# A change to a kernel

A Trainium2 kernel in Tile. Each change is traced through the code before it is run; then its result is given, and at the end why.

## The inputs

From the reference program:

~~~python
D_MODEL = 1024
BATCH = 1
SEQ = 256
DEPTH = 2
HEAD_DIM = 64
N_Q_HEADS = 8
N_KV_HEADS = 2
GROUP = N_Q_HEADS // N_KV_HEADS
WINDOW = 128
ATTN_BLOCK = WINDOW
Q_WIDTH = N_Q_HEADS * HEAD_DIM
KV_WIDTH = N_KV_HEADS * HEAD_DIM
NUM_BUCKETS = 32
MAX_DISTANCE = 128
CONV_CHANNELS = D_MODEL // 2
CONV_WIDTH = 31
EVEN_IN = Q_WIDTH + 2 * KV_WIDTH + 2 * CONV_CHANNELS
EVEN_CAT = Q_WIDTH + CONV_CHANNELS
LRU_WIDTH = D_MODEL
LRU_HEADS = 8
LRU_BLOCK = LRU_WIDTH // LRU_HEADS
LRU_CONV_WIDTH = 4
RG_LRU_C = 8.0
D_FF = 2816
RMS_EPS = 1e-6
LN_EPS = 1e-5
NEG_INF = -1e30
N_EVEN = (DEPTH + 1) // 2
N_ODD = DEPTH // 2
CHUNK = 64
Q_BLOCK = 128
SB_HEADS = 4
MLA_HEADS = 8
MLA_Q_RANK = 256
MLA_KV_RANK = 128
MLA_NOPE = 64
MLA_ROPE = 32
MLA_V = 64
ROPE_THETA = 10000.0
CK_HEADS = 4
CK_LEFT_CHUNKS = 8
REL_CLIP = 128
D_SB = SB_HEADS * HEAD_DIM
D_MLA = MLA_HEADS * MLA_V
D_CK = CK_HEADS * HEAD_DIM
D_MIX = D_SB + D_MLA + D_CK
IN_COLS = sum(IN_SIZES)
N_EXPERTS = 8
TOP_K = 2
def setup_inputs(seed=0):
    out = dict(first_inputs(seed))
    for name, value in second_inputs(seed + 1).items():
        if name != "x":
            out[name + "_2"] = value
    return out
def setup_inputs(seed=0):
    import zlib
    import numpy as np
    out = dict(_drawn_inputs(seed))
    spreads = {}
    factors = {'norm_ffn1': 2.808,
     'norm_mix': 2.686,
     'norm_ffn2': 3.775,
     'attn_sinks': 5.114,
     'conv_ln_g': 3.293,
     'conv_ln_b': 3.085,
     'gate_a_b': 8.0,
     'gate_x_b': 8.0,
     'mla_q_norm_2': 3.516,
     'mla_q_qknorm_2': 3.322,
     'mla_k_qknorm_2': 3.283,
     'ck_q_qknorm_2': 3.94,
     'ck_k_qknorm_2': 6.697}
    for name, (base, spread) in spreads.items():
        noise = np.random.default_rng([zlib.crc32(name.encode()), seed]).standard_normal(out[name].shape)
        drawn = base * np.exp(spread * noise) if base else spread * noise
        out[name] = jnp.asarray(drawn.astype(out[name].dtype))
    for name, factor in factors.items():
        out[name] = (out[name] * factor).astype(out[name].dtype)
    return out
~~~

## The kernel

This version passes the check below. Parts that the changes do not touch are left out, as marked.

~~~python
from contextlib import ExitStack
import numpy as np
import concourse.bass as bass
import concourse.tile as tile
from concourse import mybir
F32 = mybir.dt.float32
F32R = mybir.dt.float32r
I32 = mybir.dt.int32
AF = mybir.ActivationFunctionType
OP = mybir.AluOpType
AX = mybir.AxisListType
D = 1024
# ... lines 13 to 48 left out
ROW = {"f10": 0, "f11": 1, "mx0": 2, "mx1": 3, "f20": 4, "f21": 5, "fin": 6, "go0": 7, "go1": 8, "cq0": 9, "cq1": 10}
COLS = {}
def _cols(parts):
    at = 0
    out = []
    for nm, v in parts:
# ... lines 55 to 57 left out
    return np.concatenate(out, axis=1)
def _tap(w):
    return w.T.reshape(-1, 128, w.shape[0]).transpose(1, 0, 2).reshape(128, -1)
def pack(inp):
    a = {}
    a["x"] = inp["x"][0]
    for nm, f, l in FFNS:
        a[nm] = _pack_ffn(inp[f + "_wg"][l], inp[f + "_wu"][l], inp[f + "_wd"][l])
    w = inp["even_w_in"][0]
    q = w[:, :512].reshape(D, 2, 4, 64).transpose(0, 2, 1, 3).reshape(D, 512)
    w = np.concatenate([w[:, 768:1024], w[:, 1280:1536], w[:, 1024:1280], w[:, 1536:1792], q, w[:, 512:768]], axis=1)
# ... lines 69 to 71 left out
    a["sinks"] = inp["attn_sinks"]
    w = inp["odd_w_in"][0]
    w = np.concatenate([w[:, 1024:], w[:, :1024]], axis=1)
    a["ow_in"] = _pack_in(w, [(c * 512, c * 512 + 512) for c in range(4)])
    g = np.stack([inp["gate_a_w"][0], inp["gate_x_w"][0]])
    a["ogate"] = g.transpose(2, 0, 1, 3).reshape(-1)
    a["ow_out"] = _pack_out(inp["odd_w_out"][0])
    z96 = lambda v: np.concatenate([v, np.zeros(32, v.dtype)])[:, None]
# ... lines 80 to 86 left out
    for l in range(2):
        parts += [
            (f"qk_q{l}", z96(inp["mla_q_qknorm_2"][l])), (f"qk_k{l}", z96(inp["mla_k_qknorm_2"][l])),
            (f"ck_q{l}", np.tile(inp["ck_q_qknorm_2"][l], 2)[:, None]),
            (f"ck_k{l}", np.tile(inp["ck_k_qknorm_2"][l], 2)[:, None]),
        ]
    parts.append(("ada_b", inp["ada_b_2"].reshape(96, 128).T))
    parts.append(("ng", np.stack([inp["norm_mix_2"], inp["norm_ffn_2"]], axis=1).reshape(32, 128).T))
    r = inp["moe_router_2"][0]
    parts.append(("router", r.reshape(8, 128, 8).transpose(1, 0, 2).reshape(128, 64)))
    a["cols"] = _cols(parts)
    pad = lambda *v: np.concatenate([*v, np.zeros(D - sum(len(t) for t in v), np.float32)])[None]
    a["rows"] = np.concatenate(
        [inp["norm_ffn1"], inp["norm_mix"], inp["norm_ffn2"], inp["norm_final"][None], inp["group_out_norm_2"],
         pad(inp["mla_q_norm_2"][0], inp["mla_kv_norm_2"][0]), pad(inp["mla_q_norm_2"][1], inp["mla_kv_norm_2"][1])])
    w = inp["ada_w_2"].reshape(2, 4, 2, 128, 6, D).transpose(0, 4, 1, 3, 2, 5)
    a["ada_w"] = w.reshape(-1)
    cut = np.cumsum([0, 256, 256, 256, 256, 128, 32, 256, 256, 256])
# ... lines 105 to 111 stand in the diff
        a[f"w_q{l}"] = _blk(w, 0, 2, 0, 768)
        w = inp["w_kv_up_2"][l].reshape(128, 8, 2, 64).transpose(0, 2, 1, 3).reshape(128, 1024)
        a[f"w_kv{l}"] = _blk(w, 0, 1, 0, 1024)
        a[f"w_out{l}"] = _pack_out(inp["w_out_2"][l])
    b = inp["ck_rel_bias_2"][:, [0, 2, 1, 3], ::-1]
    a["ck_b"] = b.reshape(8, 257)
    a["dense"] = _pack_ffn(inp["ffn_w_gate_2"][0], inp["ffn_w_up_2"][0], inp["ffn_w_down_2"][0])
    a["moe"] = np.stack([_pack_ffn(inp["moe_w_gate_2"][0, e], inp["moe_w_up_2"][0, e], inp["moe_w_down_2"][0, e])
                         for e in range(8)])
    a["pos"] = inp["positions_2"].reshape(2, 128).T
    p = np.arange(128)
    e = np.arange(8)
    c = np.zeros((128, 1064), np.float32)
    c[:, 0:128] = p[:, None] == p[None]
    c[:, 128:256] = p[:, None] == 127 - p[None]
    c[:, 256:384] = p[:, None] < p[None]
    c[:, 384:512] = -(p[:, None] >= p[None]).astype(np.float32)
    c[:, 512:640] = np.where(p[:, None] < p[None], 0, NEG)
    c[:, 640:768] = p[None] + 1
    c[:, 768:800] = np.tile((10000.0 ** (-np.arange(0, 32, 2) / 32)).astype(np.float32), 2)[None]
# ... lines 132 to 135 left out
    dist = 255 - np.arange(384)
    d = np.clip(dist, 0, 127)
    big = np.minimum(16 + np.floor(np.log(np.maximum(d, 16) / 16) / np.log(8) * 16), 31)
    bucket = np.where(d < 16, d, big)
    ok = (dist >= 0) & (dist < 128)
    o = np.zeros((33, 384), np.float32)
    o[:32] = (np.arange(32)[:, None] == bucket[None]) & ok[None]
    o[32] = np.where(ok, 0, NEG)
# ... lines 144 to 146 left out
class K:
    def __init__(self, ctx, tc, A, out, dbg=None):
        self.tc, self.nc, self.A, self.out, self.dbg = tc, tc.nc, A, out, dbg or {}
        e = ctx.enter_context
        self.cst = e(tc.tile_pool(name="cst", bufs=1))
        self.raw_p = e(tc.tile_pool(name="raw", bufs=4))
# ... lines 153 to 156 left out
        self.ps = e(tc.tile_pool(name="ps", bufs=4, space=bass.MemoryType.PSUM))
# ... lines 158 to 161 left out
    def slot(self, i, shape, dt=F32):
        self.n += 1
        return self.slots.tile(shape, dt, tag=f"s{i}", name=f"s{i}_{self.n}", padded_shape=None)
    def small(self, tag, n, dt=F32, bufs=2):
        return self.sm_p.tile([128, n], dt, tag=tag, name=tag, bufs=bufs)
    def mm(self, n=512, tag="mm"):
        return self.ps.tile([128, n], F32, tag=tag, name=tag, padded_shape=[128, 512])
    def act(self, out, in_, func, **kw):
        return self.nc.scalar.activation(out=out, in_=in_, func=func, **kw)
    def tt(self, out, in0, in1, op):
        return self.nc.vector.tensor_tensor(out=out, in0=in0, in1=in1, op=op)
    def ts(self, out, in0, s1, s2=None, op0=OP.mult, op1=OP.add):
        if s2 is None:
            return self.nc.vector.tensor_scalar(out=out, in0=in0, scalar1=s1, scalar2=None, op0=op0)
        return self.nc.vector.tensor_scalar(out=out, in0=in0, scalar1=s1, scalar2=s2, op0=op0, op1=op1)
    def stt(self, out, in0, s, in1, op0, op1):
        return self.nc.vector.scalar_tensor_tensor(out=out, in0=in0, scalar=s, in1=in1, op0=op0, op1=op1)
    def setup(self):
# ... lines 180 to 183 left out
        self.ident = self.cst.tile([128, 128], F32, name="ident")
# ... lines 185 to 190 left out
        self.mhalf = self.cst.tile([128, 16], F32, name="mhalf")
# ... lines 192 to 200 left out
        self.upper = c[:, 128:256]
        self.negtri = c[:, 256:384]
        self.negmask = c[:, 384:512]
        self.iota = c[:, 512:640]
        self.inv = c[:, 640:672]
        self.um = c[0:1, 672:800]
        self.vm = c[0:1, 800:864]
        self.before = c[:, 864:928].rearrange("p (e j) -> p e j", e=8)
# ... lines 209 to 219 left out
        self.sinks = (sk[:, 0:8], sk[:, 8:16])
    def col(self, name, i=None, j=None):
        at, n = COLS[name]
        i, j = (0, n) if i is None else (i, i + 1 if j is None else j)
        return self.cols_t[:, at + i:at + j]
    def piece(self, src, off, nk, n, split=True):
        nc = self.nc
        raw = self.raw_p.tile([128, 2048], F32, tag="raw", name="raw")
# ... lines 228 to 231 left out
        per = max(1, 1024 // n)
# ... lines 233 to 247 left out
        mm = self.nc.tensor.matmul
# ... lines 249 to 254 left out
    def mm3_groups(self, out, xs, groups, c0, n, first, last):
        k = 0
        for gi, g in enumerate(groups):
            self.mm3(out, xs[k:k + len(g)], [(h[:, c0:c0 + n], l[:, c0:c0 + n]) for h, l in g],
                     first and gi == 0, last and gi == len(groups) - 1)
            k += len(g)
    def rstd(self, ss, n, eps, tag="r"):
        y = self.small(tag + "y", n)
        v = self.small(tag + "v", n)
        if n <= 16:
            self.nc.gpsimd.tensor_scalar(out=v, in0=ss, scalar1=eps, scalar2=None, op0=OP.add)
            self.nc.gpsimd.tensor_tensor(out=y, in0=v, in1=self.mhalf[:, :n], op=OP.pow)
        else:
            self.rstd_into(v, y, self.small(tag + "t", n), ss, 1.0, eps)
        return y
# ... lines 270 to 272 left out
        for _ in range(3):
# ... lines 274 to 292 left out
    def bcast_row(self, out, src, off, n, engine=None):
        (engine or self.nc.gpsimd).dma_start(out=out, in_=bass.AP(tensor=src.tensor, offset=src.offset + off, ap=[[0, 128], [1, n]]))
    def gain_row(self, name, i, n=D, engine=None):
        t = self.slot(i, [128, n])
        self.bcast_row(t, self.A["rows"], ROW[name] * D, n, engine)
        return t
    def split_T(self, xT, t, src, groups=(0, 1)):
        h, l = xT
        for g in groups:
# ... lines 302 to 305 left out
            pv = p.rearrange("p (k n) -> p k n", k=4)
# ... lines 307 to 319 left out
    def ffn(self, src, base, xk, tiles, finish, side=None, packed=None, tick=None, ext=()):
        nc = self.nc
        off = [base]
# ... lines 323 to 338 left out
        acc = {(t, h): self.mm(512, "acc") for t in tiles for h in range(2)}
# ... lines 340 to 360 left out
        def up_chunk(c):
# ... lines 362 to 371 left out
            banks = {}
            for j in range(2):
                ps = [nxt(4, n), nxt(4, n)] if n == 512 else [nxt(8, n)]
# ... lines 375 to 386 left out
        def trans_chunk(c):
            c0, n = CHUNKS[c]
            par = c % 2
            for i, t in enumerate(tiles):
                p = self.mm()
                if t == packed:
# ... lines 393 to 396 left out
                    sv = p[:, :m * 64].rearrange("p (k n) -> p k n", k=m)
# ... lines 398 to 442 left out
    def fmajor(self, out, xT, groups, c0, n=128):
        mm = self.nc.tensor.matmul
        todo = []
        k0 = 0
        for g in groups:
            for i, (h, l) in enumerate(g):
                todo.append((h[:, c0:c0 + n], xT[0][:, k0 + i, :]))
                todo.append((h[:, c0:c0 + n], xT[1][:, k0 + i, :]))
            for i, (h, l) in enumerate(g):
                todo.append((l[:, c0:c0 + n], xT[0][:, k0 + i, :]))
            k0 += len(g)
        for j, (a, b) in enumerate(todo):
            mm(out=out, lhsT=a, rhs=b, start=j == 0, stop=j == len(todo) - 1)
    def tmajor(self, out, xT, t, groups, c0, n):
        xs = [tuple(v[:, k, t * 128:(t + 1) * 128] for v in xT) for k in range(8)]
        self.mm3_groups(out, xs, groups, c0, n, True, True)
    def in_block(self, src, off, n):
        nk = 4 if n > 256 else 8
        out = []
        for k0 in range(0, 8, nk):
            out += self.piece(src, off, nk, n)
            off += 128 * nk * n
        return out, off
    def out_proj(self, src, xT, finish, halves=False):
        acc = {(t, h): self.mm(512, "acc") for t in range(2) for h in range(2)}
        off = 0
        ws = {}
        for kg in range(2):
            for h in range(2):
                ws[kg, h] = self.piece(src, off, 4, 512)
                off += 128 * 2048
        def go(t, kg, h):
            self.mm3_groups(acc[t, h], [tuple(v[:, kg * 4 + k, t * 128:(t + 1) * 128] for v in xT) for k in range(4)],
                            ws[kg, h], 0, 512, kg == 0, kg == 1)
        if halves:
            for t in range(2):
                for h in range(2):
                    go(t, 0, h)
        for t in range(2):
            for kg in range(1 if halves else 0, 2):
                for h in range(2):
                    go(t, kg, h)
            finish(t, [acc[t, 0], acc[t, 1]])
# ... lines 486 to 492 stand in the diff
            nh = len(heads)
            nm = self.small("nm", nh, bufs=4)
# ... lines 495 to 513 stand in the diff
        nb = len(order) * nk
        for b0 in range(0, nb, 4):
            pt = self.mm()
            n = min(4, nb - b0)
            for b in range(n):
                nc.tensor.transpose(pt[:, b * 128:(b + 1) * 128], p_sb[:, (b0 + b) * 128:(b0 + b + 1) * 128], self.ident)
            if (b0 // 4) % 2 == 0:
                self.act(pt_sb[:, b0 * 128:(b0 + n) * 128], pt[:, :n * 128], AF.Copy)
            else:
                nc.vector.tensor_copy(out=pt_sb[:, b0 * 128:(b0 + n) * 128], in_=pt[:, :n * 128])
        for i, hd in enumerate(order):
            for kb in range(nk):
                nc.tensor.matmul(out=o[:, hd * 64:(hd + 1) * 64],
                                 lhsT=pt_sb[:, (i * nk + kb) * 128:(i * nk + kb + 1) * 128],
                                 rhs=values(kb, hd), start=kb == 0, stop=kb == nk - 1)
    def even_mixer(self, xT, finish):
        nc, A = self.nc, self.A
        src = A["ew_in"]
        oh = self.slot(5, [33, 384 + 8 + 384])
        nc.gpsimd.dma_start(out=oh[:, 0:384], in_=A["oneh"])
        nc.gpsimd.dma_start(out=oh[0:32, 384:392], in_=A["relb"])
# ... lines 535 to 540 left out
        bias = self.slot(5, [128, 8, 256])
        nc.gpsimd.dma_start(out=bias, in_=bass.AP(tensor=rd.tensor, offset=rd.offset, ap=[[1, 128], [384, 8], [1, 256]]))
        sinks = self.sinks
# ... lines 544 to 547 left out
        qT = qkv[:, 0:1024].rearrange("p (m n) -> p m n", m=4)
        kT = qkv[:, 1024:1280]
        v = qkv[:, 1280:1536].rearrange("p (t n) -> p t n", t=2)
        off = 0
        for b in range(2):
            wa, off = self.in_block(src, off, 512)
# ... lines 554 to 560 left out
        wq, off = self.in_block(src, off, 512)
        pq = [self.mm() for _ in range(2)]
# ... lines 563 to 566 left out
        wkv, off = self.in_block(src, off, 256)
        pk = self.mm(256)
        self.fmajor(pk, xT, wkv, 0)
        self.act(kT, pk, AF.Copy)
        pv = self.mm(256)
# ... lines 572 to 581 left out
        pr = self.slot(6, [128, 2048])
        pt = self.slot(7, [128, 2048])
        osb = self.slot(0, [128, 2, 512])
        for t in range(2):
            nk = t + 1
            hb = 4 // nk
            banks = []
            for h0 in range(0, 8, hb):
                j = h0 // 4
                b = self.mm(512, "acc")
                view = b[:, :hb * nk * 128].rearrange("p (h k) -> p h k", h=hb)
                nc.tensor.matmul(out=view, lhsT=self.flip, rhs=bias[:, h0:h0 + hb, 256 - nk * 128:256],
                                 start=True, stop=False)
                for i in range(hb):
                    hd = h0 + i
# ... lines 597 to 599 left out
            rinv = self.small("rinv", 8)
# ... lines 601 to 625 left out
        sv = self.mm(256)
# ... lines 627 to 636 left out
    def decay(self):
# ... lines 638 to 641 left out
        s2 = self.small("l2", 8, bufs=1)
        c8 = self.small("c8", 16, bufs=1)
        self.pin(self.act(u, lam, AF.Abs))
        self.act(u, u, AF.Exp, scale=-1.0)
        self.pin(self.ts(s, u, 2.0, op0=OP.add))
# ... lines 647 to 658 left out
    def odd_mixer(self, xT, finish):
        nc, A = self.nc, self.A
        src = A["ow_in"]
# ... lines 662 to 669 left out
        off = 0
        for blk in range(2):
            w, off = self.in_block(src, off, 512)
# ... lines 673 to 685 left out
        for g, bn, dst in ((0, "ga_b", r), (1, "gx_b", ig)):
# ... lines 687 to 697 left out
        for blk in range(2):
            w, off = self.in_block(src, off, 512)
# ... lines 700 to 719 left out
    def ada(self):
        nc, A = self.nc, self.A
        cs = self.cst.tile([128, 8], F32, name="cs")
        self.act(cs, self.col("c"), AF.Silu)
        self.mod_d = self.dr.tile([96, 128], F32, name="mod")
        for l in range(2):
            mc = self.small("modc", 48, bufs=1)
            for s in range(6):
                acc = self.slot(11, [128, D])
                for pc in range(4):
                    raw = self.piece(A["ada_w"], ((l * 6 + s) * 4 + pc) * 128 * 2048, 1, 2048, split=False)
                    for i in range(2):
                        k = 2 * pc + i
                        src = raw[:, i * D:(i + 1) * D]
# ... lines 734 to 755 left out
    def mod_row(self, l, s, i):
        t = self.slot(i, [128, D])
        self.bcast_row(t, self.mod_d, (l * 6 + s) * D, D)
        return t
    def norm_mod(self, t, shift, gain, xT, src=None, r=None, both=None):
        r = self.stat_rstd() if r is None else r
        src = self.x[t] if src is None else src
# ... lines 763 to 782 left out
    def final_norm_mod(self, t, shift, gain, xT):
        nc, ss = self.nc, self.ss
# ... lines 785 to 794 left out
    def rope_tables(self):
        nc = self.nc
        pi = self.small("posi", 2, I32, bufs=1)
        nc.gpsimd.dma_start(out=pi, in_=self.A["pos"])
        pf = self.small("posf", 2, bufs=1)
        self.pin(nc.vector.tensor_copy(out=pf, in_=pi))
        two_pi = 2 * np.pi
        c1 = 6.28125
        c2 = float(np.float32(np.floor((two_pi - c1) * 2.0 ** 20) / 2.0 ** 20))
        c3 = float(np.float32(two_pi - c1 - c2))
# ... lines 805 to 809 left out
        for t in range(2):
            self.ts(av[:, t], self.inv, pf[:, t:t + 1])
        magic = 1.5 * 2.0 ** 23
        for which, quarter in ((0, 0.0), (1, 0.25)):
            self.ts(k, ang, 1.0 / two_pi, quarter)
            self.ts(k, k, magic, magic, OP.add, OP.subtract)
            r = self.sc[:, which].rearrange("p t n -> p (t n)")
            self.stt(r, k, -c1, ang, OP.mult, OP.add)
            self.stt(r, k, -c2, r, OP.mult, OP.add)
            self.stt(r, k, -c3, r, OP.mult, OP.add)
            if which:
                self.ts(r, r, float(np.float32(np.pi / 2)), op0=OP.add)
            self.ts(r, r, 3.1415925, -3.1415925, OP.min, OP.max)
            self.act(r, r, AF.Sin)
        self.ts(self.sc[:, 0, :, 0:16], self.sc[:, 0, :, 0:16], -1.0)
    def rope(self, out, src, t, nh, tmp):
        cos = self.sc[:, 1, t][:, None, :].to_broadcast([128, nh, 32])
        s0 = self.sc[:, 0, t, 0:16][:, None, :].to_broadcast([128, nh, 16])
        s1 = self.sc[:, 0, t, 16:32][:, None, :].to_broadcast([128, nh, 16])
        self.tt(tmp[:, :, 0:16], src[:, :, 16:32], s0, OP.mult)
        self.tt(tmp[:, :, 16:32], src[:, :, 0:16], s1, OP.mult)
        self.tt(out, src, cos, OP.mult)
        self.tt(out, out, tmp, OP.add)
    def mixer(self, l, xT, finish):
# ... lines 834 to 839 stand in the diff
        rd = self.dr.tile([4, 384], F32, name=f"ckd{l}")
        nc.gpsimd.dma_start(out=rd, in_=rt[0:4, :])
        cb = self.slot(8, [128, 4, 256])
        nc.gpsimd.dma_start(out=cb, in_=bass.AP(tensor=rd.tensor, offset=rd.offset, ap=[[1, 128], [384, 4], [1, 256]]))
        nc.vector.memset(cb[64:128, :, 192:256], NEG)
        nrow = self.slot(6, [128, 384])
        self.bcast_row(nrow, A["rows"], ROW[f"cq{l}"] * D, 384)
        pre = self.slot(2, [128, 2, 960])
# ... lines 848 to 947 stand in the diff
                view = b[:, :2 * nk * 128].rearrange("p (h k) -> p h k", h=2)
                mm(out=view, lhsT=self.flip, rhs=cb[:, 2 * j:2 * j + 2, 256 - nk * 128:256], start=True, stop=False)
                for i in range(2):
                    mm(out=view[:, i], lhsT=tT[64 * j:64 * j + 64, i, t * 128:(t + 1) * 128],
                       rhs=tT[64 * j:64 * j + 64, 2 + i, 0:nk * 128], start=False, stop=i == 1)
                banks.append((view, [2 * j, 2 * j + 1]))
            rinv = self.small("rinv4", 4)
            ob = self.mm(256)
            self.softmax_av(nk, banks, ppt[:, 0], ppt[:, 1],
                            lambda kb, pl: vv[:, kb, 768 + (2 * (pl % 2) + pl // 2) * 64:768 + (2 * (pl % 2) + pl // 2) * 64 + 64],
                            ob, rinv)
# ... lines 959 to 1042 stand in the diff
        rr = self.small("rtr", 128, F32R, bufs=1).rearrange("p (k e) -> p k e", k=8)
        self.pin(self.act(rr[:, :, 0:8], rt, AF.Copy))
        self.tt(rr[:, :, 8:16], rt, rr[:, :, 0:8].bitcast(F32), OP.subtract)
        self.rr = rr
        self.lg = self.small("lg", 16, bufs=1).rearrange("p (t e) -> p t e", t=2)
    def logits(self, t, xT):
        mm = self.nc.tensor.matmul
        p = self.mm(128)
        for k in range(8):
            for a in range(2):
                mm(out=p[0:16, :], lhsT=self.rr[:, k], rhs=xT[a][:, k, t * 128:(t + 1) * 128],
                   start=k == 0 and a == 0, stop=k == 7 and a == 1)
        s = self.small("lgT", 128, bufs=1)
        self.act(s[0:16, :], p[0:16, :], AF.Copy)
        q = self.mm(8)
        mm(out=q, lhsT=s[0:16, :], rhs=self.fold[0:16, :], start=True, stop=True)
        self.nc.vector.tensor_copy(out=self.lg[:, t], in_=q)
    def moe(self, h, res):
        nc, A = self.nc, self.A
        mm = nc.tensor.matmul
        self.in_moe = True
        lg = self.lg
        def sm(tag, n=16):
            return self.small(tag, n, bufs=1).rearrange("p (t e) -> p t e", t=2)
        b4 = lambda v: v[:, :, None, :].to_broadcast([128, 2, 8, 8])
        e4 = lambda v: v[:, :, :, None].to_broadcast([128, 2, 8, 8])
# ... lines 1069 to 1073 left out
        self.tt(c2, c2, self.before[:, None].to_broadcast([128, 2, 8, 8]), OP.mult)
        sel = sm("sel")
        nc.vector.tensor_reduce(out=sel, in_=tmp8[:, 0:256].rearrange("p (t e j) -> p t e j", t=2, e=8), axis=AX.X, op=OP.add)
        self.ts(sel, sel, 1.5, op0=OP.is_lt)
        pp = self.mm(24)
        sel_f = sel.rearrange("p t e -> p (t e)")
        mm(out=pp[:, 0:16], lhsT=self.upper, rhs=sel_f, start=True, stop=False)
        mm(out=pp[:, 8:16], lhsT=self.ones, rhs=sel[:, 0], start=False, stop=True)
        pos = sm("pos")
        self.stt(pos, pp[:, 0:16].rearrange("p (t e) -> p t e", t=2), 1.0, sel, OP.add, OP.mult)
        mm(out=pp[:, 16:24], lhsT=self.ones, rhs=sel[:, 0], start=True, stop=False)
        mm(out=pp[:, 16:24], lhsT=self.ones, rhs=sel[:, 1], start=False, stop=True)
# ... lines 1086 to 1097 left out
        def gather(s, nb, tab, got):
            m, one, oneT = tab
            eT = self.slot(s % 2, [128, 2, 8, 128], F32R)
            pk = m[:, 1024:2048].rearrange("p (k n) -> p k n", k=8) if nb == 2 else None
            for b in range(nb):
                w = 64 if b else 128
                for g in range(2):
                    for a in range(2):
# ... lines 1106 to 1111 left out
                        pv = p[:, 0:4 * w].rearrange("p (k n) -> p k n", k=4)
                        dst = pk[:, g * 4:g * 4 + 4, a * 64:a * 64 + 64] if b else eT[:, a, g * 4:g * 4 + 4, :]
# ... lines 1114 to 1142 left out
        for _ in range(5):
# ... lines 1144 to 1190 left out
        self.ts(place, place, 128.0, op0=OP.add)
        self.tt(pov, pos, place[:, None, :].to_broadcast([128, 2, 8]), OP.subtract)
        y = self.slot(9, [128, 2, D])
        def expert(src, nb, first, got, tick=None, g2=None):
# ... lines 1195 to 1252 left out
        def store():
            for t in range(2):
                for hh in range(2):
                    sl = slice(hh * 512, (hh + 1) * 512)
# ... lines 1257 to 1259 left out
        with self.tc.If(flag > 128):
            now = self.small("now", 8, bufs=1)
            nc.vector.memset(now, 0.0)
            pc = self.small("pc", 4, bufs=1)
            tmp = sm("ovt")
            hot = self.small("hot", 8, bufs=1)
            with self.tc.For_i(0, 8, 1) as e:
                self.tt(hot, self.iota8, now, OP.is_equal)
                for a, v in ((0, pov), (1, gate)):
                    self.tt(tmp, v, hot[:, None, :].to_broadcast([128, 2, 8]), OP.mult)
                    nc.vector.tensor_reduce(out=pc[:, 2 * a:2 * a + 2], in_=tmp, axis=AX.X, op=OP.add)
                self.ts(now, now, 1.0, op0=OP.add)
                src = A["moe"][bass.ds(e, 1)].rearrange("a n -> (a n)")
                got = rest(make(0, 1, [pc[:, t:t + 1] for t in range(2)], lambda: [pc[:, 2 + t:3 + t] for t in range(2)]))
                expert(src, 1, False, got, None, g2)
            store()
def emit(tc, A, out, dbg=None):
    with ExitStack() as ctx:
        k = K(ctx, tc, A, out, dbg)
        ada = k.ada()
        late = {("f10", 1): k.setup_cols, ("f10", 2): k.rope_tables, ("f10", 3): k.decay, ("f21", 4): k.route_w}
        seq = [("f10", "a0_ffn1"), ("mx0", "a0_mix"), ("f20", "a0_ffn2"), ("f11", "a1_ffn1"), ("mx1", "a1_mix"),
               ("f21", "a1_ffn2"), ("b0", "b0_mix"), ("d0", "b0_ffn"), ("b1", "b1_mix"), ("e1", "b1_ffn")]
        def prep(name):
            st = {"h": [None, None]}
            mod = {"b0": (0, 0), "d0": (0, 3), "b1": (1, 0), "e1": (1, 3)}.get(name)
            def rows():
# ... lines 1287 to 1293 stand in the diff
                st["xT"] = k.new_xT()
                if name == "e1":
                    st["both"] = k.slot(11, [128, 2, D])
            def stat(t, h):
                if "g" not in st:
                    rows()
                k.stat(t, h, st.get("fin"))
            def norm(t):
                if name == "b0":
                    k.final_norm_mod(t, st["sh"], st["g"], st["xT"])
                elif mod:
                    st["h"][t] = k.norm_mod(t, st["sh"], st["g"], st["xT"], both=st.get("both"))
                else:
                    k.norm_row(t, st["g"], st["xT"])
                if name == "e1":
                    k.logits(t, st["xT"])
                    if t == 0:
                        st["h"][0] = k.keep_parts(0, st["h"][0])
            return st, stat, norm
        st, stat, norm = prep("f10")
# ... lines 1314 to 1317 left out
        for i, (nm, dn) in enumerate(seq):
            xT, h = st["xT"], st["h"]
            if nm == "e1":
                k.moe(h, lambda: k.mod_row(1, 5, 8))
                break
            st, stat, norm = prep(seq[i + 1][0])
            rows = {}
            xk = lambda t, k, xT=xT: tuple(v[:, k, t * 128:(t + 1) * 128] for v in xT)
            def fin(t, acc, nm=nm, stat=stat, norm=norm, dn=dn, rows=rows):
                if nm[0] in "bd" and not rows:
                    rows["g"] = k.mod_row(int(nm[1]), 2 if nm[0] == "b" else 5, 9)
                for h in range(2):
                    if nm[0] in "bd":
# ... lines 1331 to 1372 left out
~~~

## The check

Each version is built for the chip and then run in the instruction-level simulator with its race detector on. The run must end, and the outputs must be finite and agree with the reference within bounds. A version can fail by a data race, a semaphore race, a deadlock, NaN or inf, wrong values, a read of memory that it has not written, or a refusal by the build. The simulator fills memory that was never written with NaN and refuses most reads of bytes that still belong to an earlier tile. Tile gives a tile its slot at its first write; tiles of one tag take their slots in the order in which the code first writes them, while other ready work may be reordered; a deadlock over slots is found when the kernel is built. The race detector takes semaphore waits and drains, with what follows from them, as order. Queue order serves between TensorE's matmuls and transposes, except in the row-tile case below; on another engine it does not order a compute instruction's write after an earlier compute instruction's read, whatever the distance. It also counts as data races, when nothing orders them, two engines on one PSUM bank and 32-partition quadrant, reads included; two matmuls from different row tiles of one tiling mode into one bank and quadrant; and two Pool instructions in which different Q7 cores both read or both write the same 16 partitions, the cores being counted from each operand's start partition. A wait on an engine's compute instruction covers its earlier compute instructions. Most reads of SBUF or PSUM bytes last written under another tensor's name are refused, padding included.

## Change 1, to the kernel above

~~~diff
--- before.py
+++ after.py
@@ -105,7 +105,7 @@
     s = [slice(cut[i], cut[i + 1]) for i in range(9)]
     for l in range(2):
         w = inp["w_in_2"][l]
-        w = np.concatenate([w[:, s[i]] for i in (3, 4, 5, 6, 7, 0, 1, 2, 8)], axis=1)
+        w = np.concatenate([w[:, s[i]] for i in (3, 4, 5, 0, 1, 6, 7, 2, 8)], axis=1)
         a[f"w_in{l}"] = _pack_in(w, [(0, 416), (416, 928), (928, 1440), (1440, 1952)])
         w = inp["w_q_up_2"][l].reshape(256, 8, 96)
         w = np.concatenate([w[:, :, :64].reshape(256, 512), w[:, :, 64:].reshape(256, 256)], axis=1)
@@ -486,7 +486,7 @@
     def full_res(self, t, acc, h):
         xs = self.x[t][:, h * 512:(h + 1) * 512]
         self.tt(xs, acc[h], xs, OP.add)
-    def softmax_av(self, nk, banks, p_sb, pt_sb, values, o, rinv, sinks=None, scale=1.0):
+    def softmax_av(self, nk, banks, p_sb, pt_sb, values, o, rinv, sinks=None, scale=None):
         nc = self.nc
         at = 0
         for view, heads in banks:
@@ -495,19 +495,18 @@
             nc.vector.tensor_reduce(out=nm, in_=view, axis=AX.X, op=OP.max, negate=True)
             if sinks is not None:
                 self.tt(nm, nm, sinks[1][:, heads[0]:heads[0] + nh], OP.min)
-            if scale != 1.0:
-                self.ts(nm, nm, scale)
+            if scale is not None:
+                self.tt(nm, nm, scale[:, heads[0]:heads[0] + nh], OP.mult)
             sums = self.small("sums", nh, bufs=4)
             ps = p_sb[:, at:at + nh * nk * 128].rearrange("p (h k) -> p h k", h=nh)
             for i in range(nh):
-                self.act(ps[:, i], view[:, i], AF.Exp, bias=nm[:, i:i + 1], scale=scale, accum_out=sums[:, i:i + 1])
+                self.act(ps[:, i], view[:, i], AF.Exp, bias=nm[:, i:i + 1],
+                         scale=1.0 if scale is None else scale[:, heads[i]:heads[i] + 1], accum_out=sums[:, i:i + 1])
             if sinks is not None:
                 es = self.small("es", nh, bufs=4)
                 self.tt(es, sinks[0][:, heads[0]:heads[0] + nh], nm, OP.add)
                 self.act(es, es, AF.Exp)
                 self.tt(sums, sums, es, OP.add)
-            for i, hd in enumerate(heads):
-                pass
             nc.vector.reciprocal(out=rinv[:, at // (nk * 128):at // (nk * 128) + nh], in_=sums)
             at += nh * nk * 128
         order = [hd for _, heads in banks for hd in heads]
@@ -834,6 +833,7 @@
         nc, A = self.nc, self.A
         src = A[f"w_in{l}"]
         mm = nc.tensor.matmul
+        tr = nc.tensor.transpose
         rt = self.slot(11, [128, 384])
         nc.gpsimd.dma_start(out=rt[0:4, 127:384], in_=A["ck_b"][4 * l:4 * l + 4, :])
         nc.vector.tensor_copy(out=rt[0:4, 0:127], in_=rt[0:4, 127:128].to_broadcast([4, 127]))
@@ -848,100 +848,164 @@
         vv = self.slot(9, [128, 2, 1024])
         tT = self.slot(10, [128, 8, 256])
         cqT = self.slot(3, [128, 2, 3, 256], F32R)
+        jk = self.slot(11, [128, 2048])
         kr = pre[:, :, 896:960].rearrange("p t (h n) -> p t h n", h=2)
+        krs = self.small("krs", 2)
         off = 0
         w, off = self.in_block(src, off, 416)
         for t in range(2):
             p = self.mm(416)
             self.tmajor(p, xT, t, w, 0, 416)
-            jk = self.slot(11, [128, 1536])
             ss = self.small("cqs", 2)
             self.act(jk[:, 0:256], p[:, 0:256], AF.Square, scale=1.0 / 16, accum_out=ss[:, 0:1])
             self.act(jk[:, 256:384], p[:, 256:384], AF.Square, scale=128.0 ** -0.5, accum_out=ss[:, 1:2])
             r = self.rstd(ss, 2, 1e-6, tag="cq")
             self.stt(pre[:, t, 0:256], p[:, 0:256], r[:, 0:1], nrow[:, 0:256], OP.mult, OP.mult)
             self.stt(pre[:, t, 256:384], p[:, 256:384], r[:, 1:2], nrow[:, 256:384], OP.mult, OP.mult)
-            self.rope(kr[:, t, 0:1], p[:, 384:416].rearrange("p (h n) -> p h n", h=1), t, 1, kr[:, t, 1:2])
             q = self.mm(384)
             for k in range(3):
-                nc.tensor.transpose(q[:, k * 128:(k + 1) * 128], pre[:, t, k * 128:(k + 1) * 128], self.ident)
+                tr(q[:, k * 128:(k + 1) * 128], pre[:, t, k * 128:(k + 1) * 128], self.ident)
             qv = q.rearrange("p (k n) -> p k n", k=3)
             hv = cqT[:, 0, :, t * 128:(t + 1) * 128]
             self.act(hv, qv, AF.Copy)
             self.tt(cqT[:, 1, :, t * 128:(t + 1) * 128], qv, hv.bitcast(F32), OP.subtract)
-        w, off = self.in_block(src, off, 512)
-        for t in range(2):
-            p = self.mm()
-            self.tmajor(p, xT, t, w, 0, 512)
-            jk = self.slot(11, [128, 1536])
-            self.act(jk[:, 0:512], p, AF.Square, scale=0.125)
-            ss = self.small("ckss", 8)
-            nc.vector.tensor_reduce(out=ss, in_=jk[:, 0:512].rearrange("p (h n) -> p h n", h=8), axis=AX.X, op=OP.add)
-            r = self.rstd(ss, 8, 1e-6, tag="ck")
-            self.tt(pre[:, t, 384:896].rearrange("p (h n) -> p h n", h=8), p.rearrange("p (h n) -> p h n", h=8),
-                    r[:, :, None].to_broadcast([128, 8, 64]), OP.mult)
-            q = self.mm()
-            for k in range(4):
-                nc.tensor.transpose(q[:, k * 128:(k + 1) * 128], pre[:, t, 384 + k * 128:512 + k * 128], self.ident)
-            qv = q.rearrange("p (k n) -> p k n", k=4)
-            self.act(tT[:, 0:2, t * 128:(t + 1) * 128], qv[:, 0:2], AF.Copy, scale=self.col(f"ck_q{l}"))
-            self.ts(tT[:, 2:4, t * 128:(t + 1) * 128], qv[:, 2:4], self.col(f"ck_k{l}"))
+            self.act(jk[:, 384:416], p[:, 384:416], AF.Square, scale=96.0 ** -0.5, accum_out=krs[:, t:t + 1])
+            self.rope(kr[:, t, 0:1], p[:, 384:416].rearrange("p (h n) -> p h n", h=1), t, 1, kr[:, t, 1:2])
         wq = self.piece(A[f"w_q{l}"], 0, 2, 768)
         wkv = self.piece(A[f"w_kv{l}"], 0, 1, 1024)
-        qT = self.slot(6, [128, 8, 256])
-        kT = self.slot(7, [128, 8, 256])
-        for t in range(2):
-            cx = [(cqT[:, 0, k, t * 128:(t + 1) * 128], cqT[:, 1, k, t * 128:(t + 1) * 128]) for k in range(3)]
-            qk = self.slot(4 + t, [128, 2, 8, 96])
-            pn = self.mm(512, "acc")
-            self.mm3_groups(pn, cx[0:2], wq, 0, 512, True, True)
-            pr = self.mm(256, "acc")
-            self.mm3_groups(pr, cx[0:2], wq, 512, 256, True, True)
-            pk = self.mm(512, "acc")
-            self.mm3_groups(pk, cx[2:3], wkv, 0, 512, True, True)
-            pv = self.mm(512, "acc")
-            self.mm3_groups(pv, cx[2:3], wkv, 512, 512, True, True)
-            self.act(qk[:, 0, :, 0:64], pn.rearrange("p (h n) -> p h n", h=8), AF.Copy)
-            self.act(qk[:, 1, :, 0:64], pk.rearrange("p (h n) -> p h n", h=8), AF.Copy)
-            jk = self.slot(11, [128, 1536])
-            self.rope(qk[:, 0, :, 64:96], pr.rearrange("p (h n) -> p h n", h=8), t, 8,
-                      jk[:, 0:256].rearrange("p (h n) -> p h n", h=8))
-            nc.vector.tensor_copy(out=qk[:, 1, :, 64:96], in_=kr[:, t, 0:1].to_broadcast([128, 8, 32]))
-            self.act(vv[:, t, 0:512], pv, AF.Copy)
-            qf = qk.rearrange("p a h n -> p (a h) n")
-            jk = self.slot(11, [128, 1536])
-            self.act(jk, qk.rearrange("p a h n -> p (a h n)"), AF.Square, scale=96.0 ** -0.5)
-            ss = self.small("qkss", 16)
-            nc.vector.tensor_reduce(out=ss, in_=jk.rearrange("p (h n) -> p h n", h=16), axis=AX.X, op=OP.add)
-            r = self.rstd(ss, 16, 1e-6, tag="qk")
-            self.tt(qf, qf, r[:, :, None].to_broadcast([128, 16, 96]), OP.mult)
-            for a, dst, nm in ((0, qT, "qk_q"), (1, kT, "qk_k")):
-                for g in range(2):
-                    q = self.mm()
-                    for i in range(4):
-                        nc.tensor.transpose(q[0:96, i * 128:(i + 1) * 128], qk[:, a, g * 4 + i, :], self.ident)
-                    o = dst[0:96, g * 4:g * 4 + 4, t * 128:(t + 1) * 128]
-                    qv = q[0:96, :].rearrange("p (h n) -> p h n", h=4)
-                    if a == 0:
-                        self.act(o, qv, AF.Copy, scale=self.col(f"{nm}{l}")[0:96])
-                    else:
-                        self.ts(o, qv, self.col(f"{nm}{l}")[0:96])
         w, off = self.in_block(src, off, 512)
         for b in range(2):
             p = self.mm()
             for m in range(2):
                 self.fmajor(p[:, m * 256:(m + 1) * 256], xT, w, (2 * b + m) * 128)
             self.act(tT[:, 4 + 2 * b:6 + 2 * b, :], p.rearrange("p (m n) -> p m n", m=2), AF.Copy, scale=0.125 if b == 0 else 1.0)
+        qT = self.slot(6, [128, 8, 256])
+        kT = self.slot(7, [128, 8, 256])
+        rq = []
+        for t in range(2):
+            cx = [(cqT[:, 0, k, t * 128:(t + 1) * 128], cqT[:, 1, k, t * 128:(t + 1) * 128]) for k in range(3)]
+            qk = self.slot(4 + t, [128, 2, 8, 96])
+            pk = self.mm(512, "acc")
+            self.mm3_groups(pk, cx[2:3], wkv, 0, 512, True, True)
+            pn = self.mm(512, "acc")
+            self.mm3_groups(pn, cx[0:2], wq, 0, 512, True, True)
+            pr = self.mm(256, "acc")
+            self.mm3_groups(pr, cx[0:2], wq, 512, 256, True, True)
+            pv = self.mm(512, "acc")
+            self.mm3_groups(pv, cx[2:3], wkv, 512, 512, True, True)
+            heads = lambda v: v.rearrange("p (h n) -> p h n", h=8)
+            ss = self.small("qkss", 8)
+            sq = jk[:, 512 * t:512 * t + 512]
+            self.act(sq, pk, AF.Square, scale=96.0 ** -0.5)
+            nc.vector.tensor_reduce(out=ss, in_=heads(sq), axis=AX.X, op=OP.add)
+            rk = self.small("rk", 16)
+            nc.gpsimd.tensor_scalar(out=rk[:, 8:16], in0=ss, scalar1=krs[:, t:t + 1], scalar2=1e-6, op0=OP.add, op1=OP.add)
+            nc.gpsimd.tensor_tensor(out=rk[:, 0:8], in0=rk[:, 8:16], in1=self.mhalf[:, 0:8], op=OP.pow)
+            self.tt(qk[:, 1, :, 0:64], heads(pk), rk[:, 0:8, None].to_broadcast([128, 8, 64]), OP.mult)
+            self.tt(qk[:, 1, :, 64:96], kr[:, t, 0:1].to_broadcast([128, 8, 32]), rk[:, 0:8, None].to_broadcast([128, 8, 32]), OP.mult)
+            self.act(qk[:, 0, :, 0:64], heads(pn), AF.Copy)
+            self.rope(qk[:, 0, :, 64:96], heads(pr), t, 8, heads(jk[:, 1792:2048]))
+            self.act(vv[:, t, 0:512], pv, AF.Copy)
+            for a, dst, nm in ((0, qT, "qk_q"), (1, kT, "qk_k")):
+                for g in range(2):
+                    q = self.mm()
+                    for i in range(4):
+                        tr(q[0:96, i * 128:(i + 1) * 128], qk[:, a, g * 4 + i, :], self.ident)
+                    o = dst[0:96, g * 4:g * 4 + 4, t * 128:(t + 1) * 128]
+                    qv = q[0:96, :].rearrange("p (h n) -> p h n", h=4)
+                    if g == 0:
+                        self.act(o, qv, AF.Copy, scale=self.col(f"{nm}{l}")[0:96])
+                    else:
+                        self.ts(o, qv, self.col(f"{nm}{l}")[0:96])
+            sv = jk[:, 1024:1792]
+            self.act(sv, qk[:, 0].rearrange("p h n -> p (h n)"), AF.Square, scale=96.0 ** -0.5)
+            s2 = self.small("qss", 8)
+            nc.vector.tensor_reduce(out=s2, in_=heads(sv), axis=AX.X, op=OP.add)
+            rq.append(self.rstd(s2, 8, 1e-6, tag=f"rq{t}"))
+        za = [self.mm(512, "acc") for _ in range(2)]
+        zb = [self.mm(256, "acc") for _ in range(2)]
+        for j in range(2):
+            h = slice(64 * j, 64 * j + 64)
+            for i in range(2):
+                mm(out=za[j][:, i * 256:(i + 1) * 256], lhsT=tT[h, 6 + i, 0:128], rhs=tT[h, 4 + i, 0:256],
+                   start=i == 0, stop=i == 1, skip_group_check=True)
+                mm(out=zb[j][:, i * 128:(i + 1) * 128], lhsT=tT[h, 6 + i, 128:256], rhs=tT[h, 4 + i, 128:256],
+                   start=i == 0, stop=i == 1, skip_group_check=True)
+        sp = self.raw_p.tile([128, 2, 1024], F32, tag="raw", name="sp")
+        nones = self.small("nones", 128, bufs=1)
+        nc.vector.memset(nones, -1.0)
+        for j in range(2):
+            s = sp[:, j, 0:768]
+            self.act(s[:, 0:512], za[j], AF.Abs)
+            self.act(s[:, 512:768], zb[j], AF.Abs)
+        su = sp[:, :, 0:768]
+        self.act(su, su, AF.Exp, scale=-1.0)
+        self.act(su, su, AF.Ln, bias=1.0)
+        for j in range(2):
+            s = sp[:, j, 0:768]
+            self.stt(s[:, 0:512], za[j], 0.0, s[:, 0:512], OP.max, OP.add)
+            self.stt(s[:, 512:768], zb[j], 0.0, s[:, 512:768], OP.max, OP.add)
+            up = self.upper[:, None, :].to_broadcast([128, 2, 128])
+            sa = s[:, 0:512].rearrange("p (i n) -> p i n", i=2)
+            sb = s[:, 512:768].rearrange("p (i n) -> p i n", i=2)
+            self.tt(sa[:, :, 0:128], sa[:, :, 0:128], up, OP.mult)
+            self.tt(sb, sb, up, OP.mult)
+        w, off = self.in_block(src, off, 512)
+        for t in range(2):
+            p = self.mm()
+            self.tmajor(p, xT, t, w, 0, 512)
+            pq = pre[:, t, 384:896]
+            self.act(pq, p, AF.Square, scale=0.125)
+            ss = self.small("ckss", 8)
+            nc.vector.tensor_reduce(out=ss, in_=pq.rearrange("p (h n) -> p h n", h=8), axis=AX.X, op=OP.add)
+            r = self.rstd(ss, 8, 1e-6, tag="ck")
+            self.tt(pq.rearrange("p (h n) -> p h n", h=8), p.rearrange("p (h n) -> p h n", h=8),
+                    r[:, :, None].to_broadcast([128, 8, 64]), OP.mult)
+            q = self.mm()
+            for k in range(4):
+                tr(q[:, k * 128:(k + 1) * 128], pre[:, t, 384 + k * 128:512 + k * 128], self.ident)
+            qv = q.rearrange("p (k n) -> p k n", k=4)
+            self.act(tT[:, 0:2, t * 128:(t + 1) * 128], qv[:, 0:2], AF.Copy, scale=self.col(f"ck_q{l}"))
+            self.ts(tT[:, 2:4, t * 128:(t + 1) * 128], qv[:, 2:4], self.col(f"ck_k{l}"))
         w, off = self.in_block(src, off, 512)
         for t in range(2):
             p = self.mm()
             self.tmajor(p, xT, t, w, 0, 512)
             self.act(vv[:, t, 512:1024], p, AF.Copy)
         o = self.slot(0, [128, 2, D])
-        grow = self.gain_row(f"go{l}", 1)
+        gb = self.slot(1, [128, 2, D])
+        grow = gb[:, 0]
+        self.bcast_row(grow, A["rows"], ROW[f"go{l}"] * D, D)
+        nmk = self.negmask[:, None, :].to_broadcast([128, 2, 128])
+        for j in range(2):
+            a = za[j].rearrange("p (i n) -> p i n", i=2)
+            b = zb[j].rearrange("p (i n) -> p i n", i=2)
+            sa = sp[:, j, 0:512].rearrange("p (i n) -> p i n", i=2)
+            sb = sp[:, j, 512:768].rearrange("p (i n) -> p i n", i=2)
+            kw = dict(start=False, stop=False, skip_group_check=True)
+            mm(out=b, lhsT=self.negtri, rhs=sb, **kw)
+            mm(out=b, lhsT=self.ident, rhs=nmk, start=False, stop=True, skip_group_check=True)
+            mm(out=a, lhsT=self.negtri, rhs=sa, **kw)
+            mm(out=a[:, :, 128:256], lhsT=nones, rhs=sb, **kw)
+            mm(out=a[:, :, 0:128], lhsT=self.ident, rhs=nmk, start=False, stop=True, skip_group_check=True)
+        for j in range(2):
+            self.act(sp[:, j, 512:768], zb[j], AF.Exp)
+            self.act(sp[:, j, 0:512], za[j], AF.Exp)
+        swa = sp[:, :, 0:512].rearrange("p j (i n) -> p j i n", i=2)
+        swb = sp[:, :, 512:768].rearrange("p j (i n) -> p j i n", i=2)
+        ob = self.mm()
         for t in range(2):
+            for h in range(4):
+                i, j = h // 2, h % 2
+                dst = ob[:, t * 256 + h * 64:t * 256 + h * 64 + 64]
+                vh = lambda kb: vv[:, kb, 512 + h * 64:512 + h * 64 + 64]
+                mm(out=dst, lhsT=swa[:, j, i, t * 128:(t + 1) * 128], rhs=vh(0), start=True, stop=t == 0)
+                if t:
+                    mm(out=dst, lhsT=swb[:, j, i], rhs=vh(1), start=False, stop=True)
+        self.act(o[:, :, 0:256], ob.rearrange("p (t n) -> p t n", t=2), AF.Copy)
+        def band(t):
             nk = t + 1
-            ppt = self.slot(11, [128, 2, 1024])
+            ppt = self.slot(11, [128, 2, 1024]) if t else gb[:, 1].rearrange("p (a n) -> p a n", a=2)
             banks = []
             for j in range(2):
                 b = self.mm(512, "acc")
@@ -959,84 +1023,48 @@
             self.tt(o[:, t, 768:1024].rearrange("p (i j d) -> p j i d", i=2, j=2),
                     ob.rearrange("p (j i d) -> p j i d", i=2, j=2),
                     rinv.rearrange("p (j i) -> p j i", j=2)[:, :, :, None].to_broadcast([128, 2, 2, 64]), OP.mult)
-        za = [self.mm(512, "acc") for _ in range(2)]
-        zb = [self.mm(256, "acc") for _ in range(2)]
-        for j in range(2):
-            h = slice(64 * j, 64 * j + 64)
-            for i in range(2):
-                mm(out=za[j][:, i * 256:(i + 1) * 256], lhsT=tT[h, 6 + i, 0:128], rhs=tT[h, 4 + i, 0:256],
-                   start=i == 0, stop=i == 1, skip_group_check=True)
-                mm(out=zb[j][:, i * 128:(i + 1) * 128], lhsT=tT[h, 6 + i, 128:256], rhs=tT[h, 4 + i, 128:256],
-                   start=i == 0, stop=i == 1, skip_group_check=True)
-        sp = self.slot(4, [128, 1536])
-        sw = self.slot(5, [128, 1536])
-        zs = [(za[0], 0, 512), (za[1], 512, 512), (zb[0], 1024, 256), (zb[1], 1280, 256)]
-        for z, at, n in zs:
-            self.act(sp[:, at:at + n], z, AF.Abs)
-        self.act(sp, sp, AF.Exp, scale=-1.0)
-        self.act(sp, sp, AF.Ln, bias=1.0)
-        for z, at, n in zs:
-            self.stt(sp[:, at:at + n], z, 0.0, sp[:, at:at + n], OP.max, OP.add)
-        spa = sp[:, 0:1024].rearrange("p (j i n) -> p j i n", j=2, i=2)
-        spb = sp[:, 1024:1536].rearrange("p (j i n) -> p j i n", j=2, i=2)
-        up = self.upper[:, None, None, :].to_broadcast([128, 2, 2, 128])
-        self.tt(spa[:, :, :, 0:128], spa[:, :, :, 0:128], up, OP.mult)
-        self.tt(spb, spb, up, OP.mult)
-        nones = self.small("nones", 128, bufs=1)
-        nc.vector.memset(nones, -1.0)
-        nmk = self.negmask[:, None, :].to_broadcast([128, 2, 128])
-        for j in range(2):
-            a = za[j].rearrange("p (i n) -> p i n", i=2)
-            b = zb[j].rearrange("p (i n) -> p i n", i=2)
-            kw = dict(start=False, stop=False, skip_group_check=True)
-            mm(out=a, lhsT=self.negtri, rhs=spa[:, j], **kw)
-            mm(out=a[:, :, 128:256], lhsT=nones, rhs=spb[:, j], **kw)
-            mm(out=a[:, :, 0:128], lhsT=self.ident, rhs=nmk, start=False, stop=True, skip_group_check=True)
-            mm(out=b, lhsT=self.negtri, rhs=spb[:, j], **kw)
-            mm(out=b, lhsT=self.ident, rhs=nmk, start=False, stop=True, skip_group_check=True)
-        for z, at, n in zs:
-            self.act(sw[:, at:at + n], z, AF.Exp)
-        swa = sw[:, 0:1024].rearrange("p (j i n) -> p j i n", j=2, i=2)
-        swb = sw[:, 1024:1536].rearrange("p (j i n) -> p j i n", j=2, i=2)
-        ob = self.mm()
-        for t in range(2):
-            for h in range(4):
-                i, j = h // 2, h % 2
-                dst = ob[:, t * 256 + h * 64:t * 256 + h * 64 + 64]
-                vh = lambda kb: vv[:, kb, 512 + h * 64:512 + h * 64 + 64]
-                mm(out=dst, lhsT=swa[:, j, i, t * 128:(t + 1) * 128], rhs=vh(0), start=True, stop=t == 0)
-                if t:
-                    mm(out=dst, lhsT=swb[:, j, i], rhs=vh(1), start=False, stop=True)
-        self.act(o[:, :, 0:256], ob.rearrange("p (t n) -> p t n", t=2), AF.Copy)
-        mT = (self.slot(2, [128, 8, 256], F32R), self.slot(3, [128, 8, 256], F32R))
-        for t in range(2):
+        def lowrank(t):
             nk = t + 1
             hb = 4 // nk
-            pp = self.slot(4, [128, 2048])
-            pt = self.slot(5, [128, 2048])
+            if t:
+                pp, pt = self.slot(5, [128, 2048]), self.slot(2, [128, 2048])
+            else:
+                pb = self.slot(4, [128, 2, 1024])
+                pp, pt = pb[:, 0], pb[:, 1]
             banks = []
             for h0 in range(0, 8, hb):
                 b = self.mm(512, "acc")
                 view = b[:, :hb * nk * 128].rearrange("p (h k) -> p h k", h=hb)
                 for i in range(hb):
                     mm(out=view[:, i], lhsT=qT[0:96, h0 + i, t * 128:(t + 1) * 128], rhs=kT[0:96, h0 + i, 0:nk * 128],
-                       start=True, stop=False)
-                    mm(out=view[:, i, nk * 128 - 64:nk * 128], lhsT=self.um, rhs=self.vm, start=False, stop=True)
+                       start=i == 0, stop=False, skip_group_check=True)
+                mm(out=view[:, :, nk * 128 - 64:nk * 128], lhsT=self.um, rhs=self.vm[:, None, :].to_broadcast([1, hb, 64]),
+                   start=False, stop=True, skip_group_check=True)
                 banks.append((view, list(range(h0, h0 + hb))))
             rinv = self.small("rinv", 8)
             ob = self.mm()
-            self.softmax_av(nk, banks, pp, pt, lambda kb, hd: vv[:, kb, hd * 64:hd * 64 + 64], ob, rinv)
+            self.softmax_av(nk, banks, pp, pt, lambda kb, hd: vv[:, kb, hd * 64:hd * 64 + 64], ob, rinv, scale=rq[t])
             self.tt(o[:, t, 256:768].rearrange("p (h d) -> p h d", h=8), ob.rearrange("p (h d) -> p h d", h=8),
                     rinv[:, :, None].to_broadcast([128, 8, 64]), OP.mult)
+        mT = (self.slot(3, [128, 8, 256], F32R), self.slot(10, [128, 8, 256], F32R))
+        def group_norm(t):
             ss = self.small("gss", 3)
-            jk = self.slot(11, [128, 1536])
-            cuts = ((0, 256), (256, 768), (768, 1024))
-            for g, (a, b) in enumerate(cuts):
-                self.act(jk[:, a:b], o[:, t, a:b], AF.Square, scale=(b - a) ** -0.5, accum_out=ss[:, g:g + 1])
+            jg = self.mm(512)
+            cuts = ((0, 256), (768, 1024), (256, 768))
+            for a, b in cuts:
+                g = (a + 255) // 256 - (a == 768)
+                self.act(jg[:, 0:b - a], o[:, t, a:b], AF.Square, scale=(b - a) ** -0.5, accum_out=ss[:, g:g + 1])
             r = self.rstd(ss, 3, 1e-6, tag="go")
-            for g, (a, b) in enumerate(cuts):
+            for a, b in cuts:
+                g = (a + 255) // 256 - (a == 768)
                 self.stt(o[:, t, a:b], o[:, t, a:b], r[:, g:g + 1], grow[:, a:b], OP.mult, OP.mult)
             self.split_T(mT, t, o[:, t])
+        band(0)
+        lowrank(0)
+        band(1)
+        group_norm(0)
+        lowrank(1)
+        group_norm(1)
         self.out_proj(A[f"w_out{l}"], mT, finish)
     def route_w(self):
         rt = self.col("router").rearrange("p (k e) -> p k e", k=8)
@@ -1287,7 +1315,7 @@
                 if name == "b0":
                     st["fin"] = k.gain_row("fin", 8)
                 if mod:
-                    st["sh"] = k.mod_row(mod[0], mod[1], 10)
+                    st["sh"] = k.mod_row(mod[0], mod[1], 2 if name in ("d0", "e1") else 10)
                     st["g"] = k.mod_row(mod[0], mod[1] + 1, 4 if name == "b0" else 8)
                 else:
                     st["g"] = k.first_gain if name == "f10" else k.gain_row(name, 8)
~~~

### Trace

1. Hunks in order.
- pack: `w_in` columns reordered to (3,4,5 | 0,1 | 6,7 | 2,8); block cuts unchanged.
- `softmax_av`: `scale` becomes a per-partition, per-head tile; it multiplies `nm` and feeds the Exp `scale`.
- mixer head: `tr` alias; one `jk` [128, 2048] in tag s11; new `krs`.
- Block 1: `krs` accumulates the rope-key squares; the ck block moves later.
- MLA: keys normalised through `rk` on GpSimd; query rstd kept in `rq`; acc order pk, pn, pr, pv.
- Stick-breaking: `za`, `zb` (tag acc) written earlier; `sp` [128, 2, 1024] in tag raw; `sw` dropped; `gb` in s1.
- `band`, `lowrank`, `group_norm` become functions; slots s4, s5, s2, s11; `mT` in (s3, s10); `jg` in PSUM tag mm.
- emit: `sh` row in s2 for d0 and e1.

2. Do the columns match the code order? Block 1 is cq, ckv, rope key, 416 columns. Block 2 (0,1) goes to `fmajor` into `tT[:, 4:8]`, the stick-breaking q and k. Block 3 (6,7) goes to the ck normalisation into `tT[:, 0:4]`. Block 4 (2,8) goes to `vv[:, t, 512:1024]`. The four `in_block` calls come in that order, with widths 416, 512, 512, 512 as in the cuts.

3. Key norm. `krs[:, t]` holds the sum of squares of `p[:, 384:416]` over 96, before rotation; a rotation keeps the norm. `rk[:, 8:16]` = ss + krs + 1e-6, and `rk[:, 0:8]` is its power of `mhalf`. All GpSimd operands are in SBUF, and each Q7 core stays on its own 16 partitions. `krs` is written in the block-1 loop before any read. `jk` regions: 0:416, then 0:512 and 512:1024, 1024:1792, 1792:2048, all written before being read.

4. Deferred query norm. Scores are rq·s with rq > 0 per row and head; `nm` = −max·rq and Exp computes rq·s − rq·max, the same softmax. The mask from `um`, `vm` is now multiplied by rq; its constant is in left-out lines. In `lowrank`, `start=i == 0` clears the bank's bits once, heads 1..hb−1 use disjoint columns and overwrite, and the mask matmul adds onto columns already written. This is the idiom that the Trainium skill, page "PSUM — Partial Sum Buffer", gives for groups sharing a bank. Sizes: t=0, 4·128 = 512; t=1, 2·256 = 512. `group_norm` indices: a=0 gives 0, a=768 gives 3−1 = 2, a=256 gives 1, three distinct columns.

5. Does tag raw have room while `sp` lives? `raw_p` has `bufs=4`, and `sp` is 2048 fp32 per partition, the size of `raw`. The code first writes, in order: `sp`, two pieces of block 3, two pieces of block 4. `sp` is last read by the AV matmuls, which need `vv[:, kb, 512:768]` from block 4. Three slots remain for the pieces. If `piece` frees a raw tile after its split or after its matmuls, block 3's pieces are free once their `tmajor` calls finish, which need nothing from `sp`. The body of `piece` is left out. Counting free slots, there is no cycle. If slots rotated strictly, the fourth tile after `sp` (block 4's second piece) would need `sp`'s slot and form a cycle; Tile allocates from a free pool, so that reading does not hold. `out_proj`'s four pieces come after `sp` dies.

6. Tag acc, four slots. `za`, `zb` take all four after the t=1 MLA tiles are read. They are held until the Exp into `sp`. Between lie blocks 3 and 4, which use tag mm only. `band(0)` takes two acc tiles after the Exp, which depends on nothing in `band`. `lowrank(0)` 2, `band(1)` 2, `lowrank(1)` 4: each bank is released after its Exp activations, which need no acc slot. No wait closes on itself.

7. In-place `sp`. The accumulating matmuls read `sa`, `sb`; the Exp then overwrites them. `sp[:, j, 512:768]` is read by the `nones` matmul into `a`, a tracked write-after-read on the same tile. `su` covers `0:768` of each half, all written by the Abs; `768:1024` is never read. `a` and `b` accumulate onto banks whose bits the first group set, in separate banks.

8. Slot s10. `tT` is in s10 and `mT[1]` is now in s10. `mT[1]` is first written by `split_T` in `group_norm(0)`; `tT` is last read in `band(1)`, which precedes it in code and does not depend on `group_norm(0)`. Its needs: `ppt` in s11, free after `jk`'s last read; acc slots; mm slots. Could mm tiles of `group_norm(0)` starve `band(1)`? Tiles of one tag are first written in code order, so `band(1)`'s `ob` and transposes' `pt` receive slots first. `mT[0]` in s3 follows `cqT`, dead after the MLA projections.

9. Order of first writes in tag mm. In `band` and `lowrank`, `ob` is declared before `pt` but first written after; each `pt` is freed by its copy. `jg` is freed after three Square writes, fp32, legal for ScalarE in PSUM; only ScalarE touches it.

10. Slots s4, s5, s2, s1. `pb` follows `qk` of t=0; `pp` of t=1 follows `qk` of t=1; `pt` follows `pre`, last read by the ck transposes. `pb[:, 0]` holds 8·128 = 1024; t=1 needs 2048. `band(0)` needs 4·128 = 512 per half, and `gb[:, 1]` split in two gives 512. `gb` is 8 KiB per partition; `ppt` and `pre` were already of that order.

11. The `sh` row. Left in s10 it would be written in `finish(0)` while `mT[1]` still serves t=1. It moves to s2 for d0 and e1, the stages after the two mixers, where `pt` of `lowrank(1)` is dead before `out_proj` ends. Its last reader `norm(1)` precedes the next stage; any use of s2 inside `ffn` or `moe` is in left-out lines. For b0 and b1, `sh` stays in s10 and dies before `tT` is written.

12. The slot holding the incoming `xT`. `new_xT` is left out; `xT` is last read by block 4's `tmajor`. The qk, qT, kT tiles were already written before the last `xT` read in the old order, and s1, s0 are written after it.

13. PSUM readers on two engines. `p` in block 1, `pk`, `q`, `za`: ScalarE and VectorE both read one tile, and Tile serialises same-bank pairs of two engines within a tensor. Row tiles: `za[j]`, `zb[j]` have one bank per j; the later full-array matmuls are of another tiling mode.

14. Weighing. No printed line gives a certain fault. The riskiest new access is `sp` holding one raw slot across blocks 3 and 4, closed by `bufs=4` on `raw_p`, and `mT[1]` taking s10, closed by `band(1)` standing before `group_norm(0)`. The remaining risks, a slot deadlock or a mask weakened by rq, rest on unseen lines. The forecast is a pass.

Verdict before the run: it passes the check (chance of passing: 66 in 100).

### Result

The version passed the check.

## Why change 1 passed

A near version failed with a data race:

~~~text
PsumBankConflict: PSUM bank conflict (core 0): PE WRITE(acc_8231) and the earlier PE WRITE(acc_8231) both use PSUM bank 6, partitions 0-31, and nothing orders them: the earlier instruction is PE instruction #5022 and engine PE is only synchronized with PE instructions through #5018. PSUM collision: two Tensor Engine matmuls from different row tiles (stationary operands at SBUF partitions 0 and 64, tiling mode 64x128) write the same PSUM bank quadrant (partitions 0-127 and 0-127) without ordering. The PE array runs different row tiles of one tiling mode concurrently; on trn2 this is NRT error 1004 (PSUM_COLLISION) at 4 or more fp32 columns per matmul and silently wrong sums at 1-2 columns.
[cut]
~~~

From that version to this one:

~~~diff
--- before.py
+++ after.py
@@ -924,6 +924,5 @@
             rq.append(self.rstd(s2, 8, 1e-6, tag=f"rq{t}"))
         za = [self.mm(512, "acc") for _ in range(2)]
-        zbb = self.mm(512, "acc")
-        zb = [zbb[:, 0:256], zbb[:, 256:512]]
+        zb = [self.mm(256, "acc") for _ in range(2)]
         for j in range(2):
             h = slice(64 * j, 64 * j + 64)
@@ -932,5 +931,5 @@
                    start=i == 0, stop=i == 1, skip_group_check=True)
                 mm(out=zb[j][:, i * 128:(i + 1) * 128], lhsT=tT[h, 6 + i, 128:256], rhs=tT[h, 4 + i, 128:256],
-                   start=i == 0 and j == 0, stop=i == 1 and j == 1, skip_group_check=True)
+                   start=i == 0, stop=i == 1, skip_group_check=True)
         sp = self.raw_p.tile([128, 2, 1024], F32, tag="raw", name="sp")
         nones = self.small("nones", 128, bufs=1)
@@ -940,6 +939,9 @@
             self.act(s[:, 0:512], za[j], AF.Abs)
             self.act(s[:, 512:768], zb[j], AF.Abs)
-            self.act(s, s, AF.Exp, scale=-1.0)
-            self.act(s, s, AF.Ln, bias=1.0)
+        su = sp[:, :, 0:768]
+        self.act(su, su, AF.Exp, scale=-1.0)
+        self.act(su, su, AF.Ln, bias=1.0)
+        for j in range(2):
+            s = sp[:, j, 0:768]
             self.stt(s[:, 0:512], za[j], 0.0, s[:, 0:512], OP.max, OP.add)
             self.stt(s[:, 512:768], zb[j], 0.0, s[:, 512:768], OP.max, OP.add)
~~~

The easiest place to break was the stick-breaking score matmuls. With `h = slice(64 * j, 64 * j + 64)`, `lhsT=tT[h, 6 + i, 128:256]` starts at partition 0 for j=0 and at 64 for j=1: two row tiles of one tiling mode. The Trainium skill, page "PSUM — Partial Sum Buffer", states that different row tiles cannot access one bank at the same time and that software must order them; the check counts such a pair as a data race.

The line that keeps it right is `zb = [self.mm(256, "acc") for _ in range(2)]`. `mm` pads every tile with `padded_shape=[128, 512]`, a whole 2 KiB bank, so each j owns its bank, as `za[j]` does.

The near version cut both halves from `zbb = self.mm(512, "acc")`. Its message shows one tile, `acc_8231`, bank 6, written by matmuls with "stationary operands at SBUF partitions 0 and 64", with PE synchronized only through #5018 while the earlier write is #5022. The pair is the `zb[0]` and `zb[1]` score matmuls: of the lines that differ, only the `zbb` cut puts both row tiles into one acc tile, and the others change the `start` and `stop` flags and regroup the Exp and Ln activations on `sp`. Disjoint columns do not help. Message and skill page agree. Separate tiles also let each j keep `start=i == 0` without clearing the other's written-bits. Behaviour on a chip: not run.

The trace in hindsight. Step 13 held the deciding fact: "`za[j]`, `zb[j]` have one bank per j". It gave this one line without quoting `padded_shape=[128, 512]`, and step 14 ranked `sp` in tag raw and `mT[1]` in s10 as riskier. Step 5 rested on the left-out body of `piece` and on free-pool allocation; step 4 on the unprinted mask constant; steps 11 and 12 on left-out `ffn`, `moe` and `new_xT`. The pass settles, for the build and the simulator, that no slot deadlock forms in raw, acc, s10 or s2, and that the mask scaled by `rq` stays within bounds on these inputs.

To carry over. When matmuls of one tiling mode take `lhsT` from different start partitions, here 0 and 64, and write the same 32-partition quadrant, check that each row tile owns its PSUM bank, as the bank-padded tiles give here, or that a wait or drain orders them; column halves of a one-bank tile share its bank, and TensorE queue order does not separate row tiles of one tiling mode.
